# A change to a kernel

A Trainium2 kernel in Tile for eight cores. Each change is traced through the code before it is run; then its result is given, and at the end why.

## The inputs

From the reference program:

~~~python
D_MODEL = 1024
BATCH = 1
SEQ = 256
DEPTH = 2
HEAD_DIM = 64
BLK = 128
H_SB = 4
DIL_PATTERNS = ((128, 1), (512, 4), (2048, 16))
H_PER_DIL = 2
H_DIL = H_PER_DIL * len(DIL_PATTERNS)
H_SWA_Q = 6
H_SWA_KV = 2
SWA_WINDOW = 128
N_BUCKETS = 32
MAX_REL_DIST = 2048
N_SOFT_HEADS = H_DIL + H_SWA_Q
D_FF = 2816
RMS_EPS = 1e-6
ADA_CHUNKS = 9
IN_SPLITS = (H_SB * HEAD_DIM, H_SB * HEAD_DIM, H_SB * HEAD_DIM,
             H_DIL * HEAD_DIM, H_DIL * HEAD_DIM, H_DIL * HEAD_DIM,
             H_SWA_Q * HEAD_DIM, H_SWA_KV * HEAD_DIM, H_SWA_KV * HEAD_DIM,
             D_MODEL, D_MODEL, D_MODEL)
D_IN = sum(IN_SPLITS)
kernel_name = 'hybrid_sb_dilated_swa_macaron'
_drawn_inputs = setup_float32
def setup_float32(seed: int = 0) -> dict:
    key = jax.random.key(0)
    ks = jax.random.split(key, 18)
    f32 = jnp.float32
    nrm = lambda k, shape, scale: jax.random.normal(k, shape, f32) * scale
    return {
        'x': nrm(ks[0], (BATCH, SEQ, D_MODEL), 1.0),
        'c': nrm(ks[1], (BATCH, D_MODEL), 1.0),
        'w_ada': nrm(ks[2], (DEPTH, D_MODEL, ADA_CHUNKS * D_MODEL), 0.5 * D_MODEL ** -0.5),
        'b_ada': nrm(ks[3], (DEPTH, ADA_CHUNKS * D_MODEL), 0.02),
        'norm_gain': 1.0 + nrm(ks[4], (DEPTH, 3, D_MODEL), 0.05),
        'w_ffn_gate': nrm(ks[5], (DEPTH, 2, D_MODEL, D_FF), D_MODEL ** -0.5),
        'w_ffn_up': nrm(ks[6], (DEPTH, 2, D_MODEL, D_FF), D_MODEL ** -0.5),
        'w_ffn_down': nrm(ks[7], (DEPTH, 2, D_FF, D_MODEL), D_FF ** -0.5),
        'w_in': nrm(ks[8], (DEPTH, D_MODEL, D_IN), D_MODEL ** -0.5),
        'w_br_sb': nrm(ks[9], (DEPTH, H_SB * HEAD_DIM, D_MODEL), (H_SB * HEAD_DIM) ** -0.5),
        'w_br_dil': nrm(ks[10], (DEPTH, H_PER_DIL * HEAD_DIM, D_MODEL), (H_PER_DIL * HEAD_DIM) ** -0.5),
        'w_br_swa': nrm(ks[11], (DEPTH, H_SWA_Q * HEAD_DIM, D_MODEL), (H_SWA_Q * HEAD_DIM) ** -0.5),
        'w_out': nrm(ks[12], (DEPTH, D_MODEL, D_MODEL), D_MODEL ** -0.5),
        'sinks': nrm(ks[13], (DEPTH, H_SWA_Q), 0.5),
        'rel_bias': nrm(ks[14], (N_BUCKETS, N_SOFT_HEADS), 0.5),
        'final_gain': 1.0 + nrm(ks[15], (D_MODEL,), 0.05),
    }
def setup_float32(seed=0):
    import zlib
    import numpy as np
    out = dict(_drawn_inputs(seed))
    spreads = {}
    factors = {'norm_gain': 2.844, 'sinks': 8.0}
    for name, (base, spread) in spreads.items():
        noise = np.random.default_rng([zlib.crc32(name.encode()), seed]).standard_normal(out[name].shape)
        drawn = base * np.exp(spread * noise) if base else spread * noise
        out[name] = __import__('jax').numpy.asarray(drawn.astype(out[name].dtype))
    for name, factor in factors.items():
        out[name] = (out[name] * factor).astype(out[name].dtype)
    return out
def setup_inputs():
    return {k: jnp.asarray(v).astype(jnp.bfloat16) for k, v in setup_float32(0).items()}
~~~

## The kernel

This version passes the check below.

~~~python
import math
import numpy as np
import ml_dtypes
import concourse.bass as bass
from concourse import mybir
BF = mybir.dt.bfloat16
F32 = mybir.dt.float32
I32 = mybir.dt.int32
AF = mybir.ActivationFunctionType
OP = mybir.AluOpType
AX = mybir.AxisListType
G8 = [list(range(8))]
ALLC = ("core_a", "core_b", "hbm")
NEG = -1.0e9
EPS = 1e-6
ET = mybir.EngineType
ENGS = {ET.PE, ET.DVE, ET.Activation, ET.Pool, ET.SP}
FCH = (128, 128, 96)
XL = 2.2
NBANK = 6
DEP = mybir.DependencyInfo(mybir.DependencyClass.Sync, mybir.DependencyReason.DATA)
def input_shard_spec():
    return {
        "c": (None, ALLC),
        "w_ada": (None, ALLC, None),
        "w_ffn_gate": (None, None, None, ALLC),
        "w_ffn_up": (None, None, None, ALLC),
        "w_ffn_down": (None, None, ALLC, None),
    }
def _bucket(n):
    n = np.asarray(n)
    nf = np.maximum(n, 1).astype(np.float32)
    large = 16 + (np.log(nf / np.float32(16)) / np.float32(math.log(2048 / 16)) * np.float32(16)).astype(np.int32)
    return np.where(n < 16, n, np.minimum(large, 31))
def _constants():
    bf = ml_dtypes.bfloat16
    oh = np.zeros((8, 33, 4, 384), np.float32)
    flag = np.zeros((8, 128, 8), np.float32)
    for core in range(8):
        dil = core < 2
        for i in range(384):
            rel = 255 - i
            for u, g in enumerate((0, 2, 1)):
                if dil:
                    w, d = ((128, 1), (512, 4), (2048, 16))[g]
                    ok = rel >= 0 and rel % d == 0 and rel <= w
                else:
                    ok = g == 0 and 0 <= rel <= 127
                oh[core, int(_bucket(rel)) if ok else 32, u, i] = 1.0
            if rel < 1:
                oh[core, 32, 3, i] = 1.0
        flag[core, :, 0] = 0.0 if dil else -1.0e30
        flag[core, :, 1] = 1.0 if dil else 0.0
        flag[core, :, 2] = 0.0 if dil else 1.0
        flag[core, :, 3] = NEG if dil else 0.0
        flag[core, 0:64, 4] = 1.0
        flag[core, 64:128, 4] = -0.5
        flag[core, :, 5] = 0.125
        flag[core, :, 6] = 1.0
        flag[core, 0:64, 7] = 0.125
        flag[core, 64:128, 7] = 1.0
    idn = np.eye(128, dtype=np.float32)
    mats = np.stack([idn, idn[::-1]], axis=1).astype(bf)
    return oh.reshape(8, 33, 1536).astype(bf), flag, mats
def _rev(a):
    step, n = a.ap[-1]
    return bass.AP(tensor=a.tensor, offset=a.offset + (n - 1) * step, ap=[*[list(z) for z in a.ap[:-1]], [-step, n]])
def kernel(tc, ins, outs):
    nc = tc.nc
    oh_n, flag_n, mats_n = _constants()
    oh_d = nc.inline_tensor(oh_n, name="c_onehot")
    flag_d = nc.inline_tensor(flag_n, name="c_flag")
    mats_d = nc.inline_tensor(mats_n, name="c_mats")
    toep = nc.dram_tensor("toep", [1536], BF, kind="Internal")
    pid = nc.partition_id()
    sl = (pid + 6) % 8
    nt = sl // 6
    kv = sl // 3
    is7 = sl // 7
    f0 = pid * 128
    V = nc.vector
    S_ = nc.scalar
    flight, depth = [], [3]
    def load(out, in_):
        i = nc.sync.dma_start(out=out, in_=in_)
        if len(flight) >= depth[0]:
            tc.add_manual_dep(i.ins, flight[-depth[0]].ins.name, DEP, reason="pace")
        flight.append(i)
        return i
    def small(out, in_):
        nc.scalar.dma_start(out=out, in_=in_)
    with tc.sbuf_pool(name="w", bufs=1) as wp, tc.sbuf_pool(name="f", bufs=2) as fp, \
            tc.sbuf_pool(name="ad", bufs=2) as adp, tc.sbuf_pool(name="a", bufs=2) as ap, \
            tc.sbuf_pool(name="h", bufs=4) as hp, tc.psum_pool(name="ps", bufs=6) as pp, \
            tc.psum_pool(name="pb", bufs=1) as pbig, tc.manual_schedule(engines=ENGS):
        def bank(name, dt=F32):
            return pp.tile([128, 512 if dt == F32 else 1024], dt, tag="bank", name=name)
        def big(name):
            return pbig.tile([128, 1024], F32, tag="big", name=name)
        warm = wp.tile([1, 2], F32, name="warm")
        V.memset(warm[:], 0.0)
        S_.activation(warm[:, 1:2], warm[:, 0:1], AF.Tanh)
        cs = wp.tile([128, 1], BF, name="cs")
        load(cs[:], ins["c"].rearrange("o p -> p o"))
        ada = {0: adp.tile([128, 9216], BF, tag="ada", name="ada0")}
        def load_ada(l, a, b):
            for i in range(a, b):
                load(ada[l][:, i * 1024:(i + 1) * 1024], ins["w_ada"][l, :, i * 1024:(i + 1) * 1024])
        load_ada(0, 0, 2)
        mats = wp.tile([128, 2, 128], BF, name="mats")
        small(mats[:], mats_d[:])
        idn, anti = mats[:, 0, :], mats[:, 1, :]
        bad = wp.tile([72, 2, 128], BF, name="bad")
        small(bad[:], ins["b_ada"].rearrange("l (n p) -> n l p", p=128))
        gn = wp.tile([56, 128], BF, name="gn")
        small(gn[0:48, :], ins["norm_gain"].rearrange("l j (n p) -> (l j n) p", p=128))
        small(gn[48:56, :], ins["final_gain"].rearrange("(n p) -> n p", p=128))
        xo = wp.tile([128, 2, 128], BF, name="xo")
        small(xo[:], ins["x"][0].rearrange("(t p) n -> p t n", p=128)[:, :, bass.ds(f0, 128)])
        wg, wu, wd, win, wb, wo = {}, {}, {}, {}, {}, {}
        def load_gu(l, f):
            wg[l, f] = fp.tile([128, 8, 352], BF, tag="wg", name=f"wg{l}{f}")
            wu[l, f] = fp.tile([128, 8, 352], BF, tag="wu", name=f"wu{l}{f}")
            for w_, s_ in ((wg, "w_ffn_gate"), (wu, "w_ffn_up")):
                src = ins[s_][l, f].rearrange("(k p) n -> p k n", p=128)
                for a, b in ((0, 3), (3, 6), (6, 8)):
                    load(w_[l, f][:, a:b], src[:, a:b])
        def load_d(l, f):
            wd[l, f] = fp.tile([128, 3, 1024], BF, tag="wd", name=f"wd{l}{f}")
            for k in range(2):
                load(wd[l, f][:, k, :], ins["w_ffn_down"][l, f, 128 * k:128 * k + 128])
            load(wd[l, f][0:96, 2, :], ins["w_ffn_down"][l, f, 256:352])
        def load_attn(l):
            wi = ins["w_in"][l].rearrange("(k p) n -> p k n", p=128)
            w = win[l] = wp.tile([128, 8, 960], BF, name=f"win{l}")
            offs = [
                (0, sl * 64 + 1920 - nt * 1536), (64, sl * 64 + nt * 512),
                (128, kv * 64 + 2304 - nt * 1280 + is7 * 64), (192, sl * 64 + 256 + nt * 640),
                (256, pid * 64 + 1024), (320, pid * 64 + 1408),
                (384, kv * 64 + 2432 - nt * 1024 + is7 * 64), (448, sl * 64 + 512 + nt * 768), (512, pid * 64 + 1792),
            ]
            for d, o in offs:
                load(w[:, :, d:d + 64], wi[:, :, bass.ds(o, 64)])
            for b in range(3):
                for a in (0, 4):
                    load(w[:, a:a + 4, 576 + 128 * b:704 + 128 * b], wi[:, a:a + 4, bass.ds(f0 + 2560 + 1024 * b, 128)])
        def load_out(l):
            a = wb[l] = wp.tile([128, 8, 128], BF, name=f"wb{l}")
            cols = bass.ds(f0, 128)
            load(a[0:64, 0:2], ins["w_br_dil"][l].rearrange("(h d) n -> d h n", d=64)[:, :, cols])
            load(a[0:64, 2:8], ins["w_br_swa"][l].rearrange("(h d) n -> d h n", d=64)[:, :, cols])
            load(a[64:128, 2:6], ins["w_br_sb"][l].rearrange("(h d) n -> d h n", d=64)[:, :, cols])
            wo[l] = wp.tile([128, 8, 128], BF, name=f"wo{l}")
            for k in (0, 4):
                load(wo[l][:, k:k + 4], ins["w_out"][l].rearrange("(k p) n -> p k n", p=128)[:, k:k + 4, cols])
        load_gu(0, 0)
        load_d(0, 0)
        def attn_consts():
            fr = wp.tile([1, 1536], BF, name="fr")
            for g in range(4):
                pf = bank("pf")
                nc.tensor.matmul(pf[0:1, 0:384], rb[:, g:g + 1], oh[:, g * 384:(g + 1) * 384], start=True, stop=True)
                V.tensor_scalar(out=fr[:, g * 384:(g + 1) * 384], in0=pf[0:1, 0:384], scalar1=8.0, scalar2=None, op0=OP.mult)
            nc.gpsimd.dma_start(out=toep[:].unsqueeze(0), in_=fr[:])
            V.tensor_scalar(out=snf[:], in0=snk[:], scalar1=flag[:, 2:3], scalar2=flag[:, 3:4], op0=OP.mult, op1=OP.add)
            V.tensor_scalar(out=snf8[:], in0=snf[:], scalar1=8.0, scalar2=None, op0=OP.mult)
        ones_c = wp.tile([128, 1], BF, name="ones_c")
        V.memset(ones_c[:], 1.0)
        ones8 = wp.tile([8, 128], F32, name="ones8")
        V.memset(ones8[:], 1.0)
        halft = wp.tile([128, 256], F32, name="halft")
        V.memset(halft[:], 0.5)
        idf = wp.tile([128, 128], F32, name="idf")
        Fs = [wp.tile([128, 130], F32, name="F0"), wp.tile([128, 258], F32, name="F1")]
        for h in range(2):
            V.memset(Fs[h][:, 128 * (h + 1):128 * (h + 1) + 1], 1.0)
        csf = wp.tile([128, 4], F32, name="csf")
        sc = wp.tile([128, 2], BF, name="sc")
        S_.activation(csf[:, 0:1], cs[:], AF.Tanh, scale=0.5)
        V.tensor_scalar(out=csf[:, 1:2], in0=csf[:, 0:1], scalar1=0.5, scalar2=0.5, op0=OP.mult, op1=OP.add)
        V.tensor_tensor(out=csf[:, 2:3], in0=csf[:, 1:2], in1=cs[:], op=OP.mult)
        V.tensor_copy(out=sc[:, 0:1], in_=csf[:, 2:3])
        V.tensor_tensor(out=csf[:, 3:4], in0=csf[:, 2:3], in1=sc[:, 0:1], op=OP.subtract)
        V.tensor_copy(out=sc[:, 1:2], in_=csf[:, 3:4])
        flag = wp.tile([128, 8], F32, name="flag")
        rb = wp.tile([33, 4], BF, name="rb")
        oh = wp.tile([33, 1536], BF, name="oh")
        snk = wp.tile([128, 2], BF, name="snk")
        snf = wp.tile([128, 2], F32, name="snf")
        snf8 = wp.tile([128, 2], F32, name="snf8")
        Bt = wp.tile([128, 4, 256], BF, name="Bt")
        small(flag[:], flag_d[bass.ds(pid, 1)].rearrange("o p f -> (o p) f"))
        small(oh[:], oh_d[bass.ds(pid, 1)].rearrange("o p f -> (o p) f"))
        V.memset(rb[:], 0.0)
        V.memset(rb[32:33, :], NEG)
        for g, ho in enumerate(((sl + 6) % 12, pid + 4, pid + 2)):
            small(rb[0:32, g:g + 1], ins["rel_bias"][:, bass.ds(ho, 1)])
        for l in range(2):
            small(snk[:, l:l + 1], ins["sinks"][l:l + 1, bass.ds(sl % 6, 1)].broadcast_to([128, 1]))
        modf = wp.tile([128, 2, 72], F32, name="modf")
        mown = wp.tile([128, 2, 9], F32, name="mown")
        badT = wp.tile([128, 144], F32, name="badT")
        def mod_send(l, a, b):
            n = b - a
            pm = bank("pm")
            for i, c in enumerate(range(a, b)):
                nc.tensor.matmul(pm[:, 2 * i:2 * i + 2], ada[l][:, c * 128:(c + 1) * 128], sc[:], start=True, stop=True)
            ms = wp.tile([128, n], F32, name=f"ms{l}{a}")
            V.tensor_reduce(ms[:], pm[:, 0:2 * n].rearrange("p (f two) -> p f two", two=2), axis=AX.X, op=OP.add)
            mr = wp.tile([128, 8, n], F32, name=f"mr{l}{a}")
            with tc.collective(replica_groups=G8, shared_outs=[mr[:]], sems=1, stream="M") as cc:
                inc = cc.remote_dma_broadcast_einops(mr[:], ms[:], remote_sem=cc.sems[0], repeat="R p f -> S p R f")
                cc.wait_inc(cc.sems[0], inc, acquire=[mr[:]])
            return mr
        def mod_recv(mr, l, a, b):
            n = b - a
            ma = wp.tile([128, n], F32, name=f"ma{l}{a}")
            V.tensor_reduce(ma[:], mr[:].rearrange("p r f -> p f r"), axis=AX.X, op=OP.add)
            V.tensor_tensor(out=modf[:, l, a:b], in0=ma[:], in1=badT[:, l * 72 + a:l * 72 + b], op=OP.add)
            v = modf[:, l, a:b].rearrange("p (c r) -> p c r", r=8)
            V.tensor_copy(out=mown[:, l, a // 8:b // 8].unsqueeze(2), in_=v[:, :, bass.ds(pid, 1)])
        mr0 = mod_send(0, 0, 16)
        pb = bank("pb", BF)
        for l in range(2):
            nc.tensor.transpose(pb[:, l * 72:(l + 1) * 72], bad[:, l, :], idn[0:72, 0:72])
        nc.tensor.transpose(pb[:, 144:200], gn[:], idn[0:56, 0:56])
        V.tensor_copy(out=badT[:], in_=pb[:, 0:144])
        gown = wp.tile([128, 7], F32, name="gown")
        gall = wp.tile([128, 7, 8], F32, name="gall")
        V.tensor_copy(out=gall[:], in_=pb[:, 144:200].rearrange("p (a r) -> p a r", r=8))
        V.tensor_scalar(out=gown[:].unsqueeze(2), in0=gall[:, :, bass.ds(pid, 1)], scalar1=2.0, scalar2=None, op0=OP.mult)
        V.tensor_copy(out=idf[:], in_=idn)
        px = bank("px", BF)
        xs = []
        for h in range(2):
            nc.tensor.transpose(px[:, h * 128:(h + 1) * 128], xo[:, h, :], idn)
        for h in range(2):
            x0 = hp.tile([128, 128], F32, name="xT")
            V.tensor_copy(out=x0[:], in_=px[:, h * 128:(h + 1) * 128])
            xs.append(x0)
        s1 = wp.tile([128, 6], F32, name="s1")
        m2h = wp.tile([128, 6], F32, name="m2h")
        half = wp.tile([128, 3], F32, name="half")
        V.memset(half[:], 0.25)
        V.memset(half[:, 1:2], 0.5)
        def mod_own(l, a, b):
            mv = mown[:, l].rearrange("p (j t) -> p j t", t=3)
            j0, j1 = (a // 8 + 1) // 3, (b // 8 + 1) // 3
            i = slice(l * 3 + j0, l * 3 + j1)
            if j1 > j0:
                V.scalar_tensor_tensor(out=s1[:, i].unsqueeze(2), in0=mv[:, j0:j1, 1:2], scalar=1.0, in1=gown[:, i].unsqueeze(2), op0=OP.add, op1=OP.mult)
            j0, j1 = a // 24, b // 24
            i = slice(l * 3 + j0, l * 3 + j1)
            if j1 > j0:
                V.tensor_tensor(out=m2h[:, i].unsqueeze(2), in0=mv[:, j0:j1, 2:3], in1=half[:, j0:j1].unsqueeze(2), op=OP.mult)
        mod_recv(mr0, 0, 0, 16)
        mod_own(0, 0, 16)
        def st(ops, after="", out="", lat=0.0, get=0, put=0, big=0):
            return (ops.split(), after.split(), out, lat, get, put, big)
        def gather(x, pay, name, bufs, h):
            sq = hp.tile([128, 128], BF, name="sq")
            S_.activation(sq[:], x[:], AF.Square)
            W = pay.shape[-1]
            H = hp.tile([128, 8, W], BF, name=name, bufs=bufs)
            with tc.collective(replica_groups=G8, shared_outs=[H[:]], sems=1, stream=f"h{h}") as cc:
                inc = cc.remote_dma_broadcast_einops(H[:], pay[:], remote_sem=cc.sems[0], repeat="R p f -> S p R f")
                cc.wait_inc(cc.sems[0], inc, acquire=[H[:]])
            yield st("P.07 A.2", "x", "ss", lat=1.4, get=1, put=1)
            pq = bank("pq")
            nc.tensor.matmul(pq[0:1, 0:128], ones_c[:], sq[:], start=True, stop=True)
            sr = hp.tile([1, 128], F32, name="sr")
            S_.activation(sr[:], pq[0:1, 0:128], AF.Copy, bias=128 * EPS)
            ss = hp.tile([8, 128], F32, name="ss")
            with tc.collective(replica_groups=G8, shared_outs=[ss[:]], sems=1, stream=f"s{h}") as cc:
                inc = cc.remote_dma_broadcast_einops(ss[:], sr[:], remote_sem=cc.sems[0], repeat="R p f -> S (R p) f")
                cc.wait_inc(cc.sems[0], inc, acquire=[ss[:]])
            return H, ss
        def m0_col(l, jj):
            pay = hp.tile([128, 130], BF, name="pay")
            V.tensor_copy(out=pay[:, 128:130], in_=mown[:, l, 3 * jj:3 * jj + 1].broadcast_to([128, 2]))
            return pay
        def gather_h(x, pay, l, jj, h):
            i = l * 3 + jj
            V.tensor_scalar(out=pay[:, 0:128], in0=x[:], scalar1=s1[:, i:i + 1], scalar2=None, op0=OP.mult)
            return (yield from gather(x, pay, "H", 3, h))
        def col_scale(ss):
            yield st("P.1", "ss", "pc", get=1)
            pc = bank("pc")
            nc.tensor.matmul(pc[:, 0:1], ss[:], ones8[:, 0:1], start=True, stop=True)
            yield st("V.95", "pc", "rc", put=1)
            z = pc[:, 0:1]
            y = hp.tile([128, 5], F32, name="rc")
            V.tensor_scalar(out=y[:, 0:1].bitcast(I32), in0=z.bitcast(I32), scalar1=-0.5, scalar2=float(0x5F3759DF), op0=OP.mult, op1=OP.add)
            V.scalar_tensor_tensor(out=y[:, 1:2], in0=z, scalar=y[:, 0:1], in1=y[:, 0:1], op0=OP.mult, op1=OP.mult)
            V.scalar_tensor_tensor(out=y[:, 2:3], in0=y[:, 1:2], scalar=3.0, in1=y[:, 0:1], op0=OP.subtract, op1=OP.mult)
            V.scalar_tensor_tensor(out=y[:, 3:4], in0=z, scalar=y[:, 2:3], in1=y[:, 2:3], op0=OP.mult, op1=OP.mult)
            V.scalar_tensor_tensor(out=y[:, 4:5], in0=y[:, 3:4], scalar=12.0, in1=y[:, 2:3], op0=OP.subtract, op1=OP.mult)
            y = y[:, 4:5]
            return y
        def row_scale(y):
            yield st("P.25 A.16", "rc", "rs", get=1, put=1)
            pr = bank("pr")
            nc.tensor.matmul(pr[:, 0:128], y.broadcast_to([128, 128]), idf[:], start=True, stop=True)
            rs = hp.tile([128, 128], F32, name="rs")
            S_.copy(rs[:], pr[:, 0:128])
            return rs
        def residual(pz, x, i, nxt):
            pay = m0_col(*nxt) if nxt else None
            yield st("V.6 A.2", "pz", "x", put=1)
            xn = hp.tile([128, 128], F32, name="xT")
            V.scalar_tensor_tensor(out=xn[:], in0=pz[:, 0:128], scalar=m2h[:, i:i + 1], in1=x[:], op0=OP.mult, op1=OP.add)
            return xn, pay
        def bc3(rs, n, parts=128):
            return rs[0:parts].unsqueeze(1).broadcast_to([parts, n, 128])
        shared = {}
        def ffn(x, H, ss, l, f, jj, h, nxt):
            i = l * 3 + jj
            act = ap.tile([128, 3, 128], BF, name="act")
            nn = 129 if h == 0 else 128
            pgs, ts = [], {}
            def gates(c):
                n = FCH[c]
                yield st("P1.2", "H", f"g{c}", get=1)
                pg = bank("pg")
                for e, w_ in enumerate((wg[l, f], wu[l, f])):
                    for k in range(8):
                        nc.tensor.matmul(pg[0:n, 256 * e:256 * e + nn], w_[:, k, c * 128:c * 128 + n], H[:, k, 0:nn], start=(k == 0 and e == 0), stop=(k == 7 and e == 1))
                pgs.append(pg)
            def ev1(c):
                yield st("V.46 A.62" if h else "V.6 A.62", f"g{c} rs", f"e{c}", put=1)
                n, pg = FCH[c], pgs[c]
                pv = pg[0:n].rearrange("p (e f) -> p e f", e=2)
                if h == 0:
                    bc = ap.tile([128, 3], F32, name=f"bc{c}")
                    V.tensor_copy(out=bc[0:n, 0:2].unsqueeze(2), in_=pv[:, :, 128:129])
                    V.tensor_scalar(out=bc[0:n, 2:3], in0=pg[0:n, 128:129], scalar1=0.5, scalar2=None, op0=OP.mult)
                    shared[l, f, c] = bc
                bc = shared[l, f, c]
                t12 = ap.tile([128, 2, 128], F32, name="t12", bufs=3)
                V.tensor_tensor(out=t12[0:n], in0=pv[:, :, 0:128], in1=bc3(rs, 2, n), op=OP.mult)
                tb = ap.tile([128, 128], F32, name="t1b", bufs=3)
                S_.activation(tb[0:n], t12[0:n, 0], AF.Identity, bias=bc[0:n, 0:1])
                th = ap.tile([128, 128], F32, name="thf", bufs=3)
                S_.activation(th[0:n], t12[0:n, 0], AF.Tanh, bias=bc[0:n, 2:3], scale=0.5)
                ts[c] = t12, tb, th, bc
            def ev2(c):
                yield st("V.5", f"e{c}", f"a{c}")
                n = FCH[c]
                t12, tb, th, bc = ts[c]
                yy = ap.tile([128, 128], F32, name="yy")
                V.scalar_tensor_tensor(out=yy[0:n], in0=t12[0:n, 1], scalar=bc[0:n, 1:2], in1=tb[0:n], op0=OP.add, op1=OP.mult)
                V.scalar_tensor_tensor(out=act[0:n, c, :], in0=th[0:n], scalar=1.0, in1=yy[0:n], op0=OP.add, op1=OP.mult)
            pd = []
            def down(c):
                yield st("P.6", f"a{c}", f"d{c}", get=2 if c == 0 else 0)
                n = FCH[c]
                if c == 0:
                    pd.extend([bank("pda"), bank("pdb")])
                for m in range(8):
                    nc.tensor.matmul(pd[m // 4][:, m % 4 * 128:(m % 4 + 1) * 128], wd[l, f][0:n, c, m * 128:(m + 1) * 128], act[0:n, c, :], start=(c == 0 and m % 4 == 0), stop=(c == 2 and m % 4 == 3))
            yield from gates(0)
            rc = yield from col_scale(ss)
            rs = yield from row_scale(rc)
            yield from gates(1)
            yield from ev1(0)
            yield from gates(2)
            yield from ev1(1)
            yield from ev2(0)
            yield from down(0)
            yield from ev1(2)
            yield from ev2(1)
            yield from down(1)
            yield from ev2(2)
            yield from down(2)
            yield st("A.6", "d2", "D0", put=1)
            D = ap.tile([128, 8, 128], BF, name="D")
            S_.copy(D[:, 0:4].rearrange("p a b -> p (a b)"), pd[0][:])
            yield st("V.6", "d2", "D", lat=XL, put=1)
            V.tensor_copy(out=D[:, 4:8].rearrange("p a b -> p (a b)"), in_=pd[1][:])
            Rv = ap.tile([128, 8, 128], BF, name="Rv")
            with tc.collective(replica_groups=G8, shared_outs=[Rv[:]], sems=1, stream=f"h{h}") as cc:
                inc = cc.remote_dma_broadcast_einops(Rv[:], D[:], remote_sem=cc.sems[0], rearrange="R p S f -> S p R f")
                cc.wait_inc(cc.sems[0], inc, acquire=[Rv[:]])
            yield st("P.55", "D", "pz", get=1)
            pz = bank("pz")
            for r in range(8):
                nc.tensor.matmul(pz[:, 0:128], idn, Rv[:, r, :], start=(r == 0), stop=(r == 7))
            return (yield from residual(pz, x, i, nxt))
        m0b = wp.tile([128, 2, 8], BF, name="m0b")
        def v_bias(l):
            p = bank("pvb")
            for k in range(8):
                nc.tensor.matmul(p[:, 0:192], m0b[:, l, k:k + 1].broadcast_to([128, 128]), win[l][:, k, 384:576], start=(k == 0), stop=(k == 7))
            bv = wp.tile([128, 192], F32, name=f"bv{l}")
            S_.copy(bv[:], p[:, 0:192])
            return bv
        def attn(x, H, ss, l, h, nxt):
            w = win[l]
            nn = 129 if h == 0 else 128
            nk = h + 1
            wd_ = 128 * nk
            if h == 0:
                shared["K", l], shared["K2", l], shared["V", l] = [], [], []
            Ks, K2s, Vs = shared["K", l], shared["K2", l], shared["V", l]
            yield st("P.6", "H", "q2", get=1)
            pq = bank("pqk")
            pqv = pq[:, 0:387].rearrange("p (b f) -> p b f", f=129)
            def qk_mm(bs):
                for b in bs:
                    for k in range(8):
                        nc.tensor.matmul(pq[:, 129 * b:129 * b + nn], w[:, k, 128 * b:128 * b + 128], H[:, k, 0:nn], start=(k == 0 and b == 2), stop=(k == 7 and b == 1))
            qk_mm((2,))
            yield st("P1.2", "H", "q01")
            qk_mm((0, 1))
            rc = yield from col_scale(ss)
            rs = yield from row_scale(rc)
            yield st("V.5", "rs q01", "k2q")
            if h == 0:
                bq = ap.tile([128, 3], F32, name="bq")
                V.tensor_copy(out=bq[:].unsqueeze(2), in_=pqv[:, :, 128:129])
                shared["bq", l] = bq
            bq = shared["bq", l]
            qk = ap.tile([128, 3, 128], F32, name="qkf")
            qkb = hp.tile([128, 3, 128], BF, name="qkb")
            V.tensor_tensor(out=qk[:, 2], in0=pqv[:, 2, 0:128], in1=rs[:], op=OP.mult)
            V.tensor_scalar(out=qkb[:, 2], in0=qk[:, 2], scalar1=bq[:, 2:3], scalar2=None, op0=OP.add)
            V.tensor_tensor(out=qk[:, 0:2], in0=pqv[:, 0:2, 0:128], in1=bc3(rs, 2), op=OP.mult)
            yield st("A.35", "k2q", "qkA", put=1)
            S_.activation(qkb[:, 0], qk[:, 0], AF.Identity, bias=bq[:, 0:1])
            V.tensor_scalar(out=qkb[:, 1], in0=qk[:, 1], scalar1=bq[:, 1:2], scalar2=None, op0=OP.add)
            if h == 0:
                yield st("P.8 A.2", "H", "bv", get=1, put=1)
                shared["bv", l] = v_bias(l)
            bv = shared["bv", l]
            yield st("P.8", "H", "pv", get=1)
            pv = bank("pv")
            for k in range(8):
                nc.tensor.matmul(pv[:, 0:192], H[:, k, 0:128], w[:, k, 384:576], start=(k == 0), stop=(k == 7))
            yield st("P.06 A.2", "k2q", "k2", get=1, put=1)
            pk = bank("pk")
            nc.tensor.matmul(pk[0:64, 0:128], idn[:, 64:128], qkb[:, 2, :], start=True, stop=True)
            k2 = hp.tile([64, 128], BF, name="k2")
            S_.copy(k2[:], pk[0:64, 0:128])
            Ks.append(qkb)
            K2s.append(k2)
            yield st("P.6", "k2 qkA", "S", big=1)
            Sb = big("S")
            Sv = Sb[:].rearrange("p (g f) -> p g f", g=4)
            for e in range(2):
                nc.tensor.matmul(Sv[:, 2 * e:2 * e + 2, 0:wd_], anti, Bt[:, 2 * e:2 * e + 2, 256 - wd_:256], start=True, stop=False)
            for g, lo in ((2, 64), (3, 64), (0, 0), (1, 0)):
                for c in range(nk):
                    lh = qkb[lo:lo + 64, 0, :] if g != 1 else qkb[0:64, 2, :]
                    rh = Ks[c][lo:lo + 64, 1, :] if g != 1 else K2s[c][:]
                    nc.tensor.matmul(Sv[:, g, 128 * c:128 * c + 128], lh, rh, start=False, stop=(c == nk - 1 and g in (1, 3)))
            yield st("V.9" if h else "V.5", "S", "mx")
            mx = ap.tile([128, 4], F32, name="mx")
            V.tensor_reduce(mx[:, 0:1], Sv[:, 0:3, 0:wd_], axis=AX.XY, op=OP.max)
            V.tensor_scalar(out=mx[:, 1:2], in0=mx[:, 0:1], scalar1=snf8[:, l:l + 1], scalar2=-0.125, op0=OP.max, op1=OP.mult)
            u = ap.tile([128, 256], F32, name="u")
            S_.activation(u[:, 0:wd_], Sv[:, 3, 0:wd_], AF.Tanh, scale=-0.0625)
            yield st("A.95" if h else "A.7", "mx", "ex", big=-1)
            P = ap.tile([128, 4, 256], BF, name="P")
            den = ap.tile([128, 4], F32, name="den")
            S_.activation(P[:, 0:3, 0:wd_], Sv[:, 0:3, 0:wd_], AF.Exp, bias=mx[:, 1:2], scale=0.125, accum_out=den[:, 0:1])
            S_.activation(den[:, 1:2], snf[:, l:l + 1], AF.Exp, bias=mx[:, 1:2])
            yield st("V.26", "pv", "V", put=1)
            Vt = hp.tile([128, 192], BF, name="Vt")
            V.scalar_tensor_tensor(out=Vt[:], in0=pv[:, 0:192], scalar=rc, in1=bv[:], op0=OP.mult, op1=OP.add)
            Vs.append(Vt)
            yield st("V1.0" if h else "V.6", "mx", "sb")
            V.tensor_scalar(out=u[:, 0:wd_], in0=u[:, 0:wd_], scalar1=1.0, scalar2=None, op0=OP.add)
            F = Fs[h]
            V.tensor_tensor_scan(_rev(F[:, 0:wd_]), _rev(u[:, 0:wd_]), halft[:, 0:wd_], 1.0, OP.mult, OP.mult)
            V.scalar_tensor_tensor(out=P[:, 3, 0:wd_], in0=u[:, 0:wd_], scalar=2.0, in1=F[:, 1:wd_ + 1], op0=OP.subtract, op1=OP.mult)
            yield st("V.45", "ex", "dg")
            V.tensor_tensor(out=den[:, 2:3], in0=den[:, 0:1], in1=den[:, 1:2], op=OP.add)
            V.reciprocal(den[:, 3:4], den[:, 2:3])
            dg = ap.tile([128, 128], BF, name="dg")
            V.tensor_scalar(out=dg[:], in0=idn, scalar1=den[:, 3:4], scalar2=None, op0=OP.mult)
            yield st("P1.8", "H", "pgt", get=1)
            pgt = bank("pgt")
            for b in range(3):
                for k in range(8):
                    nc.tensor.matmul(pgt[:, 129 * b:129 * b + nn], w[:, k, 576 + 128 * b:704 + 128 * b], H[:, k, 0:nn], start=(k == 0 and b == 0), stop=(k == 7 and b == 2))
            pgv = pgt[:, 0:387].rearrange("p (b f) -> p b f", f=129)
            yield st("P.25", "sb dg", "ptb", get=1)
            pts = [None, bank("ptb")]
            def trans(gs):
                for g in gs:
                    for c in range(nk):
                        o = ((g % 2) * nk + c) * 128
                        nc.tensor.matmul(pts[g // 2][:, o:o + 128], P[:, g, c * 128:(c + 1) * 128], idn if g == 3 else dg[:], start=True, stop=True)
            PT = ap.tile([128, 4, 2, 128], BF, name="PT")
            trans((3, 2))
            yield st("A.5" if h else "A.3", "ptb", "PTb", put=1)
            S_.copy(PT[:, 2:4, 0:nk, :], pts[1][:, 0:256 * nk].rearrange("p (g c f) -> p g c f", g=2, c=nk))
            yield st("P.25", "dg", "pta", get=1)
            pts[0] = bank("pta")
            trans((0, 1))
            yield st("V.6" if h else "V.35", "pta", "PTa", put=1)
            V.tensor_copy(out=PT[:, 0:2, 0:nk, :], in_=pts[0][:, 0:256 * nk].rearrange("p (g c f) -> p g c f", g=2, c=nk))
            yield st("P.5" if h else "P.3", "PTa PTb V", "po", get=1)
            po = bank("po")
            for c in range(nk):
                nc.tensor.matmul(po[64:128, 0:128], Vs[c][:, 64:128], PT[:, 3, c, :], start=(c == 0), stop=(c == nk - 1))
            for g, vs in ((2, 1), (0, 0), (1, 2)):
                for c in range(nk):
                    nc.tensor.matmul(po[0:64, 0:128], Vs[c][:, 64 * vs:64 * vs + 64], PT[:, g, c, :], start=(g == 2 and c == 0), stop=(g == 1 and c == nk - 1))
            yield st("A.2", "po", "oT", lat=XL, put=1)
            oT = ap.tile([128, 128], BF, name="oT")
            S_.activation(oT[:], po[:, 0:128], AF.Copy, scale=flag[:, 4:5])
            O = ap.tile([128, 8, 128], BF, name="O")
            with tc.collective(replica_groups=G8, shared_outs=[O[:]], sems=1, stream=f"h{h}") as cc:
                inc = cc.remote_dma_broadcast_einops(O[:], oT[:], remote_sem=cc.sems[0], repeat="R p f -> S p R f")
                cc.wait_inc(cc.sems[0], inc, acquire=[O[:]])
            yield st("V.55 A.9", "pgt rs", "tg", put=1)
            if h == 0:
                gb = ap.tile([128, 3], F32, name="gb")
                V.tensor_scalar(out=gb[:].unsqueeze(2), in0=pgv[:, :, 128:129], scalar1=0.5, scalar2=None, op0=OP.mult)
                shared["gb", l] = gb
            gb = shared["gb", l]
            tg = ap.tile([128, 3, 128], F32, name="tg")
            V.tensor_tensor(out=tg[:], in0=pgv[:, :, 0:128], in1=bc3(rs, 3), op=OP.mult)
            for b in range(3):
                S_.activation(tg[:, b, :], tg[:, b, :], AF.Tanh, bias=gb[:, b:b + 1], scale=0.5)
            yield st("P.9", "oT", "br", get=2)
            A = wb[l]
            pbr = bank("pbr")
            pbs = bank("pbs")
            for r in range(2, 6):
                nc.tensor.matmul(pbs[:, 0:128], A[64:128, r, :], O[64:128, r, :], start=(r == 2), stop=(r == 5))
            for b, rr in ((0, (0, 1)), (1, (2, 3, 4, 5, 6, 7))):
                for r in rr:
                    nc.tensor.matmul(pbr[:, b * 128:(b + 1) * 128], A[0:64, r, :], O[0:64, r, :], start=(r == 0), stop=(r == 7))
            yield st("V1.1", "br tg", "mg", lat=XL, put=2)
            prod = ap.tile([128, 3, 128], F32, name="prod")
            V.scalar_tensor_tensor(out=prod[:, 0], in0=tg[:, 0], scalar=1.0, in1=pbs[:, 0:128], op0=OP.add, op1=OP.mult)
            V.scalar_tensor_tensor(out=prod[:, 1:3].rearrange("p b f -> p (b f)"), in0=tg[:, 1:3].rearrange("p b f -> p (b f)"), scalar=1.0, in1=pbr[:, 0:256], op0=OP.add, op1=OP.mult)
            mg = ap.tile([128, 128], BF, name="mg")
            V.tensor_tensor(out=prod[:, 0, :], in0=prod[:, 0, :], in1=prod[:, 1, :], op=OP.add)
            V.tensor_tensor(out=mg[:], in0=prod[:, 0, :], in1=prod[:, 2, :], op=OP.add)
            M = ap.tile([128, 8, 128], BF, name="M")
            with tc.collective(replica_groups=G8, shared_outs=[M[:]], sems=1, stream=f"h{h}") as cc:
                inc = cc.remote_dma_broadcast_einops(M[:], mg[:], remote_sem=cc.sems[0], repeat="R p f -> S p R f")
                cc.wait_inc(cc.sems[0], inc, acquire=[M[:]])
            yield st("P.55", "mg", "pz", get=1)
            pz = bank("pz")
            for k in range(8):
                nc.tensor.matmul(pz[:, 0:128], wo[l][:, k, :], M[:, k, :], start=(k == 0), stop=(k == 7))
            return (yield from residual(pz, x, l * 3 + 1, nxt))
        def final(x, h):
            y = hp.tile([128, 128], BF, name="y")
            V.tensor_scalar(out=y[:], in0=x[:], scalar1=gown[:, 6:7], scalar2=None, op0=OP.mult)
            yield st("P.1 V.2", "x", "yt", get=1, put=1)
            py = bank("py", BF)
            nc.tensor.transpose(py[:, 0:128], y[:], idn)
            yt = hp.tile([128, 128], BF, name="yt")
            V.tensor_copy(out=yt[:], in_=py[:, 0:128])
            Y, ss = yield from gather(x, yt, "Y", 2, h)
            rc = yield from col_scale(ss)
            yield st("V.7", "rc", "out")
            ot = hp.tile([128, 8, 128], BF, name="ot", bufs=2)
            V.tensor_scalar(out=ot[:, 0:4], in0=Y[:, 0:4], scalar1=rc, scalar2=None, op0=OP.mult)
            S_.activation(ot[:, 4:8], Y[:, 4:8], AF.Copy, scale=rc)
            nc.sync.dma_start(out=outs[0][0, h * 128:(h + 1) * 128, :], in_=ot[:].rearrange("p r f -> p (r f)"))
        mrs = {}
        def send(l, a, b):
            yield st(f"P{(b - a) * 0.027:.2f} V.2", "", f"M{l}{a}", lat=XL, get=1, put=1)
            mrs[l, a] = mod_send(l, a, b)
        def recv(l, a, b):
            yield st("V.5" if b - a < 30 else "V1.2", f"M{l}{a}", f"mod{l}{a}")
            mod_recv(mrs[l, a], l, a, b)
            mod_own(l, a, b)
            if a <= 24 < b:
                V.tensor_copy(out=m0b[:, l, :], in_=modf[:, l, 24:32])
        def net(h):
            x = xs[h]
            pay = m0_col(0, 0)
            yield st("V.3 A.2", "", "x")
            H, ss = yield from gather_h(x, pay, 0, 0, h)
            for l in range(2):
                x, pay = yield from ffn(x, H, ss, l, 0, 0, h, (l, 1))
                H, ss = yield from gather_h(x, pay, l, 1, h)
                x, pay = yield from attn(x, H, ss, l, h, (l, 2))
                H, ss = yield from gather_h(x, pay, l, 2, h)
                x, pay = yield from ffn(x, H, ss, l, 1, 2, h, (1, 0) if l == 0 else None)
                if l == 0:
                    H, ss = yield from gather_h(x, pay, 1, 0, h)
            yield from final(x, h)
        def consts():
            yield st("P.8 V1.5", "", "con", get=1, put=1)
            attn_consts()
        def table():
            nc.gpsimd.dma_start(out=Bt[:], in_=bass.AP(tensor=toep, offset=0, ap=[[1, 128], [384, 4], [1, 256]]))
            yield from ()
        def last_third():
            yield from send(0, 48, 72)
        def weights(l, f):
            load_gu(l, f)
            load_d(l, f)
            if f == 0:
                load_attn(1)
                load_out(1)
            yield from ()
        beside = {
            (0, 0, "pc"): consts,
            (0, 0, "d0"): lambda: send(0, 16, 48),
            (0, 0, "D0"): table,
            (0, 0, "pz"): lambda: recv(0, 16, 48),
            (1, 0, "pz"): lambda: weights(1, 0),
            (0, 1, "ptb"): last_third,
            (0, 1, "pz"): lambda: recv(0, 48, 72),
            (1, 1, "pz"): lambda: send(1, 0, 72),
            (0, 2, "pz"): lambda: recv(1, 0, 72),
            (1, 2, "pz"): lambda: weights(1, 1),
        }
        def placed(h):
            stage = -1
            for d in net(h):
                if (h, stage, d[2]) in beside:
                    yield from beside[h, stage, d[2]]()
                stage += d[2] == "x"
                yield d
        load_ada(0, 2, 6)
        load_attn(0)
        load_out(0)
        load_ada(0, 6, 9)
        load_gu(0, 1)
        load_d(0, 1)
        ada[1] = adp.tile([128, 9216], BF, tag="ada", name="ada1")
        load_ada(1, 0, 9)
        live, bigs, now = 0, 0, 0.0
        done = [{}, {}]
        free = {"P": 0.0, "V": 0.0, "A": 0.0}
        gens = [placed(0), placed(1)]
        nxt = [next(g) for g in gens]
        cnt = [{}, {}]
        while any(nxt):
            best = None
            for h in range(2):
                if nxt[h] is None:
                    continue
                ops, after, out, lat, get, put, bg = nxt[h]
                if live + get > NBANK or (bg > 0 and bigs):
                    continue
                if h == 1 and out[0] != "M" and cnt[0].get(out, 0) <= cnt[1].get(out, 0):
                    continue
                t0 = max([free[ops[0][0]]] + [done[h].get(a, done[1 - h].get(a, 0.0) if a[0] == "M" else 0.0) for a in after])
                key = (t0, h)
                if best is None or key < best[0]:
                    best = (key, h)
            assert best is not None, (nxt, live, bigs)
            (t0, _), h = best
            ops, after, out, lat, get, put, bg = nxt[h]
            live += get - put
            bigs += bg
            t = t0
            for o in ops:
                t = max(t, free[o[0]]) + float(o[1:])
                free[o[0]] = t
                t += 0.15
            done[h][out] = t + lat
            if out == "x":
                done[h]["H"] = t + XL
            nxt[h] = next(gens[h], None)
            cnt[h][out] = cnt[h].get(out, 0) + 1
~~~

## The check

Each version is built for the chip and then run in the instruction-level simulator with its race detector on. The run must end, and the outputs must be finite and agree with the reference within bounds. A version can fail by a data race, a semaphore race, a deadlock, NaN or inf, wrong values, a read of memory that it has not written, or a refusal by the build. The simulator fills memory that was never written with NaN and refuses most reads of bytes that still belong to an earlier tile. Tile gives a tile its slot at its first write; tiles of one tag take their slots in the order in which the code first writes them, while other ready work may be reordered; a deadlock over slots is found when the kernel is built. The race detector takes semaphore waits and drains, with what follows from them, as order. Queue order serves between TensorE's matmuls and transposes, except in the row-tile case below; on another engine it does not order a compute instruction's write after an earlier compute instruction's read, whatever the distance. It also counts as data races, when nothing orders them, two engines on one PSUM bank and 32-partition quadrant, reads included; two matmuls from different row tiles of one tiling mode into one bank and quadrant; and two Pool instructions in which different Q7 cores both read or both write the same 16 partitions, the cores being counted from each operand's start partition. A wait on an engine's compute instruction covers its earlier compute instructions. Most reads of SBUF or PSUM bytes last written under another tensor's name are refused, padding included.

## Change 1, to the kernel above

~~~diff
--- before.py
+++ after.py
@@ -155,13 +155,12 @@
                 load(wo[l][:, k:k + 4], ins["w_out"][l].rearrange("(k p) n -> p k n", p=128)[:, k:k + 4, cols])
         load_gu(0, 0)
         load_d(0, 0)
+        fr = wp.tile([1, 1536], BF, name="fr")
         def attn_consts():
-            fr = wp.tile([1, 1536], BF, name="fr")
             for g in range(4):
                 pf = bank("pf")
                 nc.tensor.matmul(pf[0:1, 0:384], rb[:, g:g + 1], oh[:, g * 384:(g + 1) * 384], start=True, stop=True)
                 V.tensor_scalar(out=fr[:, g * 384:(g + 1) * 384], in0=pf[0:1, 0:384], scalar1=8.0, scalar2=None, op0=OP.mult)
-            nc.gpsimd.dma_start(out=toep[:].unsqueeze(0), in_=fr[:])
             V.tensor_scalar(out=snf[:], in0=snk[:], scalar1=flag[:, 2:3], scalar2=flag[:, 3:4], op0=OP.mult, op1=OP.add)
             V.tensor_scalar(out=snf8[:], in0=snf[:], scalar1=8.0, scalar2=None, op0=OP.mult)
         ones_c = wp.tile([128, 1], BF, name="ones_c")
@@ -260,35 +259,30 @@
         def gather(x, pay, name, bufs, h):
             sq = hp.tile([128, 128], BF, name="sq")
             S_.activation(sq[:], x[:], AF.Square)
+            yield st("P.07 V.07", "x", "H", lat=XL, get=1, put=1)
             W = pay.shape[-1]
+            pq = bank("pq")
+            nc.tensor.matmul(pq[:, 0:1], sq[:], ones_c[:], start=True, stop=True)
+            V.tensor_scalar(out=pay[:, W - 2:W].bitcast(F32), in0=pq[:, 0:1], scalar1=128 * EPS, scalar2=None, op0=OP.add)
             H = hp.tile([128, 8, W], BF, name=name, bufs=bufs)
             with tc.collective(replica_groups=G8, shared_outs=[H[:]], sems=1, stream=f"h{h}") as cc:
                 inc = cc.remote_dma_broadcast_einops(H[:], pay[:], remote_sem=cc.sems[0], repeat="R p f -> S p R f")
                 cc.wait_inc(cc.sems[0], inc, acquire=[H[:]])
-            yield st("P.07 A.2", "x", "ss", lat=1.4, get=1, put=1)
-            pq = bank("pq")
-            nc.tensor.matmul(pq[0:1, 0:128], ones_c[:], sq[:], start=True, stop=True)
-            sr = hp.tile([1, 128], F32, name="sr")
-            S_.activation(sr[:], pq[0:1, 0:128], AF.Copy, bias=128 * EPS)
-            ss = hp.tile([8, 128], F32, name="ss")
-            with tc.collective(replica_groups=G8, shared_outs=[ss[:]], sems=1, stream=f"s{h}") as cc:
-                inc = cc.remote_dma_broadcast_einops(ss[:], sr[:], remote_sem=cc.sems[0], repeat="R p f -> S (R p) f")
-                cc.wait_inc(cc.sems[0], inc, acquire=[ss[:]])
-            return H, ss
+            return H
         def m0_col(l, jj):
-            pay = hp.tile([128, 130], BF, name="pay")
+            pay = hp.tile([128, 132], BF, name="pay")
             V.tensor_copy(out=pay[:, 128:130], in_=mown[:, l, 3 * jj:3 * jj + 1].broadcast_to([128, 2]))
             return pay
         def gather_h(x, pay, l, jj, h):
             i = l * 3 + jj
             V.tensor_scalar(out=pay[:, 0:128], in0=x[:], scalar1=s1[:, i:i + 1], scalar2=None, op0=OP.mult)
             return (yield from gather(x, pay, "H", 3, h))
-        def col_scale(ss):
-            yield st("P.1", "ss", "pc", get=1)
-            pc = bank("pc")
-            nc.tensor.matmul(pc[:, 0:1], ss[:], ones8[:, 0:1], start=True, stop=True)
-            yield st("V.95", "pc", "rc", put=1)
-            z = pc[:, 0:1]
+        def col_scale(H):
+            yield st("V1.1", "H", "rc")
+            z = hp.tile([128, 1], F32, name="z")
+            W = H.shape[-1]
+            V.tensor_reduce(z[:], H[:, :, W - 2:W].bitcast(F32).rearrange("p r o -> p (r o)"), axis=AX.X, op=OP.add)
+            z = z[:]
             y = hp.tile([128, 5], F32, name="rc")
             V.tensor_scalar(out=y[:, 0:1].bitcast(I32), in0=z.bitcast(I32), scalar1=-0.5, scalar2=float(0x5F3759DF), op0=OP.mult, op1=OP.add)
             V.scalar_tensor_tensor(out=y[:, 1:2], in0=z, scalar=y[:, 0:1], in1=y[:, 0:1], op0=OP.mult, op1=OP.mult)
@@ -313,7 +307,7 @@
         def bc3(rs, n, parts=128):
             return rs[0:parts].unsqueeze(1).broadcast_to([parts, n, 128])
         shared = {}
-        def ffn(x, H, ss, l, f, jj, h, nxt):
+        def ffn(x, H, l, f, jj, h, nxt):
             i = l * 3 + jj
             act = ap.tile([128, 3, 128], BF, name="act")
             nn = 129 if h == 0 else 128
@@ -358,8 +352,8 @@
                     pd.extend([bank("pda"), bank("pdb")])
                 for m in range(8):
                     nc.tensor.matmul(pd[m // 4][:, m % 4 * 128:(m % 4 + 1) * 128], wd[l, f][0:n, c, m * 128:(m + 1) * 128], act[0:n, c, :], start=(c == 0 and m % 4 == 0), stop=(c == 2 and m % 4 == 3))
+            rc = yield from col_scale(H)
             yield from gates(0)
-            rc = yield from col_scale(ss)
             rs = yield from row_scale(rc)
             yield from gates(1)
             yield from ev1(0)
@@ -394,7 +388,7 @@
             bv = wp.tile([128, 192], F32, name=f"bv{l}")
             S_.copy(bv[:], p[:, 0:192])
             return bv
-        def attn(x, H, ss, l, h, nxt):
+        def attn(x, H, l, h, nxt):
             w = win[l]
             nn = 129 if h == 0 else 128
             nk = h + 1
@@ -402,6 +396,7 @@
             if h == 0:
                 shared["K", l], shared["K2", l], shared["V", l] = [], [], []
             Ks, K2s, Vs = shared["K", l], shared["K2", l], shared["V", l]
+            rc = yield from col_scale(H)
             yield st("P.6", "H", "q2", get=1)
             pq = bank("pqk")
             pqv = pq[:, 0:387].rearrange("p (b f) -> p b f", f=129)
@@ -412,7 +407,6 @@
             qk_mm((2,))
             yield st("P1.2", "H", "q01")
             qk_mm((0, 1))
-            rc = yield from col_scale(ss)
             rs = yield from row_scale(rc)
             yield st("V.5", "rs q01", "k2q")
             if h == 0:
@@ -555,14 +549,14 @@
             yield st("P.1 V.2", "x", "yt", get=1, put=1)
             py = bank("py", BF)
             nc.tensor.transpose(py[:, 0:128], y[:], idn)
-            yt = hp.tile([128, 128], BF, name="yt")
-            V.tensor_copy(out=yt[:], in_=py[:, 0:128])
-            Y, ss = yield from gather(x, yt, "Y", 2, h)
-            rc = yield from col_scale(ss)
+            yt = hp.tile([128, 130], BF, name="yt")
+            V.tensor_copy(out=yt[:, 0:128], in_=py[:, 0:128])
+            Y = yield from gather(x, yt, "Y", 2, h)
+            rc = yield from col_scale(Y)
             yield st("V.7", "rc", "out")
             ot = hp.tile([128, 8, 128], BF, name="ot", bufs=2)
-            V.tensor_scalar(out=ot[:, 0:4], in0=Y[:, 0:4], scalar1=rc, scalar2=None, op0=OP.mult)
-            S_.activation(ot[:, 4:8], Y[:, 4:8], AF.Copy, scale=rc)
+            V.tensor_scalar(out=ot[:, 0:4], in0=Y[:, 0:4, 0:128], scalar1=rc, scalar2=None, op0=OP.mult)
+            S_.activation(ot[:, 4:8], Y[:, 4:8, 0:128], AF.Copy, scale=rc)
             nc.sync.dma_start(out=outs[0][0, h * 128:(h + 1) * 128, :], in_=ot[:].rearrange("p r f -> p (r f)"))
         mrs = {}
         def send(l, a, b):
@@ -578,19 +572,22 @@
             x = xs[h]
             pay = m0_col(0, 0)
             yield st("V.3 A.2", "", "x")
-            H, ss = yield from gather_h(x, pay, 0, 0, h)
+            H = yield from gather_h(x, pay, 0, 0, h)
             for l in range(2):
-                x, pay = yield from ffn(x, H, ss, l, 0, 0, h, (l, 1))
-                H, ss = yield from gather_h(x, pay, l, 1, h)
-                x, pay = yield from attn(x, H, ss, l, h, (l, 2))
-                H, ss = yield from gather_h(x, pay, l, 2, h)
-                x, pay = yield from ffn(x, H, ss, l, 1, 2, h, (1, 0) if l == 0 else None)
+                x, pay = yield from ffn(x, H, l, 0, 0, h, (l, 1))
+                H = yield from gather_h(x, pay, l, 1, h)
+                x, pay = yield from attn(x, H, l, h, (l, 2))
+                H = yield from gather_h(x, pay, l, 2, h)
+                x, pay = yield from ffn(x, H, l, 1, 2, h, (1, 0) if l == 0 else None)
                 if l == 0:
-                    H, ss = yield from gather_h(x, pay, 1, 0, h)
+                    H = yield from gather_h(x, pay, 1, 0, h)
             yield from final(x, h)
         def consts():
             yield st("P.8 V1.5", "", "con", get=1, put=1)
             attn_consts()
+        def toep_store():
+            nc.gpsimd.dma_start(out=toep[:].unsqueeze(0), in_=fr[:])
+            yield from ()
         def table():
             nc.gpsimd.dma_start(out=Bt[:], in_=bass.AP(tensor=toep, offset=0, ap=[[1, 128], [384, 4], [1, 256]]))
             yield from ()
@@ -604,7 +601,8 @@
                 load_out(1)
             yield from ()
         beside = {
-            (0, 0, "pc"): consts,
+            (0, 0, "rc"): consts,
+            (0, 0, "rs"): toep_store,
             (0, 0, "d0"): lambda: send(0, 16, 48),
             (0, 0, "D0"): table,
             (0, 0, "pz"): lambda: recv(0, 16, 48),
@@ -661,7 +659,5 @@
                 free[o[0]] = t
                 t += 0.15
             done[h][out] = t + lat
-            if out == "x":
-                done[h]["H"] = t + XL
             nxt[h] = next(gens[h], None)
             cnt[h][out] = cnt[h].get(out, 0) + 1
~~~

### Trace

1. The diff in order.
 - `fr` is created outside `attn_consts`, and the store to `toep` leaves that function.
 - `gather`: the `ss` collective and tiles `sr`, `ss` go. The token sum becomes `pq[:, 0:1]`, is written as F32 into the last two BF columns of `pay`, and travels in the H collective, now after a yield with `out="H"`.
 - `pay` grows from 130 to 132 columns.
 - `col_scale` takes H, drops bank `pc`, and reduces eight F32 values into a new tile `z`.
 - `ffn` and `attn` call `col_scale` first.
 - `yt` grows to 130 columns; `ot` reads `Y[..., 0:128]`.
 - `net` loses `ss`; `toep_store` is added.
 - `beside` keys: `"pc"` becomes `"rc"`, and `"rs"` is new.
 - The driver no longer sets `done[h]["H"]` on `x`.

2. `fr`. Is it written before it is read? Key `(0, 0, "rc")` yields `con` ahead of net's `rc`; resuming it runs `attn_consts`, whose four passes write columns 0:384, 384:768, 768:1152 and 1152:1536. The rc code and `gates(0)` follow, and only on reaching `rs` does `toep_store` issue the DMA. `table` runs at `D0`, later still, so write `fr`, store `toep`, read `toep` keeps its sequence, both DMAs through gpsimd as before. Stage is 0 at each of these keys because the first `x` raised it from -1. The name `fr` has one tile in a one-buffer pool, so no slot is contested.

3. The new matmul: `nc.tensor.matmul(pq[:, 0:1], sq[:], ones_c[:], ...)`. `sq` is [128 features, 128 tokens] as stationary operand, `ones_c` is [128,1] moving. By the Trainium skill's TensorE page the product is `lhsT.T @ rhs`, so partition t holds the feature sum of token t. The old form had tokens along the free axis; `col_scale` then turned them onto partitions. Orientation agrees. Adding 128·EPS on each of eight cores gives 1024·EPS in total, as before.

4. The packed write. `pay[:, 130:132].bitcast(F32)` starts at byte 260, a multiple of 4; for `yt`, columns 128:130 start at byte 256. The operand becomes [128,1] F32, equal to `pq[:, 0:1]`. VectorE may read PSUM and write SBUF. Are all 132 columns written? `m0_col` writes 128:130, `gather_h` 0:128, this line 130:132. For `yt`, the copy writes 0:128 and this line 128:130. No unwritten byte is sent. The DMA is traced after all three writes, so it depends on them.

5. The packed read. H is [128,8,132] with a 264-byte block per rank; column 130 of rank r is at byte 264r+260: 260, 1316 for r=4, 2108 for r=7, all aligned and inside 2112 bytes. For Y the block is 260 bytes and the value sits at 260r+256, also aligned, ending at 2080. `p r o -> p (r o)` with o=1 gives [128,8], reduced on X into `z` [128,1]. Partition p of each rank block is token p, matching the sender. The whole tile is received under the H name. Can the model columns be disturbed? Matmuls read at most `0:129`, so the packed columns never enter a product; the last `ot` lines read `0:128`.

6. F32 halves moved as BF. The low half of an F32 sum is an arbitrary 16-bit word, and about one in 256 looks like a bf16 NaN or inf. Does any arithmetic interpret it as bf16? Only the collective's copy moves it, BF to BF with no cast, and each reader uses the F32 view. Whether a copy is checked for finite content is not decided by the printed lines; the Trainium skill does not say either. This remains a small residual.

7. `col_scale` arithmetic. `z` now lies in SBUF and is read both as I32 and F32, as the PSUM operand was. In `scalar_tensor_tensor` the inputs `z` and `y` both start at partition 0, so the two-quadrant warning on the VectorE page does not apply. The chain through y0..y4 is same-engine read after write; Tile supplies those waits. `z` and `rc` have four buffers; `rc` lives to `Vt` in attention, with one use per half, so at most two are live.

8. Bank count. Before, `pc` took one bank at `pc` and returned it at `rc`; both entries are gone. `gather` takes and returns one within its step. FFN per half: g0 1, rs transient 2, g1 2, e0 1, g2 2, e1 1, d0 3, e2 2, D0 1, D 0. Maximum 3, and 3+3 equals 6. Attention peaks at 2 after `pgt`, `ptb`. `live` returns to zero, so the assertion finds a candidate: half 0 can always proceed even with half 1 holding three. `big` accounting is untouched, and half 1 reaches `S` only after half 0's `ex`.

9. Slots of H, three buffers over both halves. Sequence H(0,0), H(1,0), H(0,1), then H(1,1) takes the slot of H(0,0), whose last readers are half 0's gate matmuls and the V reduction. Those were traced before half 0 reached its next gather. Could half 0 run far ahead? The driver picks by earliest `t0`, and both halves share P and V times, which keeps them near each other. The later emission of the H send only moves its slot claim later.

10. Driver bookkeeping. `done[h]["H"]` now comes from `out="H"` with `lat=XL`, so `rc`, `g0`, `q2` still find it. Half 1's count rule for `H` is met once half 0 has passed its own `H`. `"V1.1"` and `"P.07 V.07"` parse. No remaining key names `pc`, and no caller still passes `ss`.

11. Semaphores and removed waits. With the `s{h}` stream goes its wait on `ss`; the only reader of `ss` went with it. The H collective keeps its own `cc.sems[0]` and `acquire=[H[:]]`, which now covers the sums too. Each gather has one send and one wait on stream `h{h}`, in the same traced sequence on all cores.

12. Space. H grows by 3·32 bytes, Y by 2·32, `pay` and `yt` by little, `z` is small; four `sr` and four `ss` tiles of 512 bytes go. The total falls.

13. Weighing. No race, cycle or shape fault follows from the lines. The riskiest access is the F32 read of the last two BF columns of H; it is closed by the aligned write in `gather` before the send and by `acquire=[H[:]]`. The residual is a finite check on copied bf16 patterns. The forecast is a pass.

Verdict before the run: it passes the check (chance of passing: 72 in 100).

### Result

The version produced NaN or inf.

~~~text
concourse.bass_interp.WorkerFailure: Worker process crashed during simulation: 1 (exit code 1), 3 (exit code 1), 5 (exit code 1)
Worker 1 raised bass_rust.NonfiniteError: pay_297 has 1 nan elements, 0.005918560606060606%
(The other workers' errors are in this exception's `raised`, and on stderr.)
~~~

## Trying a fix

Step 6 named this fault. Worker 1's `pay_297` has 1 NaN among 128·132 = 16896 BF elements, the printed 0.005918560606060606%; likely a low half of the F32 sum. The other workers' errors are not printed. The repair must send the sum as finite BF numbers: rounded value plus remainder.

~~~diff
--- before.py
+++ after.py
@@ -264,5 +264,8 @@
             pq = bank("pq")
             nc.tensor.matmul(pq[:, 0:1], sq[:], ones_c[:], start=True, stop=True)
-            V.tensor_scalar(out=pay[:, W - 2:W].bitcast(F32), in0=pq[:, 0:1], scalar1=128 * EPS, scalar2=None, op0=OP.add)
+            sf = hp.tile([128, 1], F32, name="sf")
+            V.tensor_scalar(out=sf[:], in0=pq[:, 0:1], scalar1=128 * EPS, scalar2=None, op0=OP.add)
+            V.tensor_copy(out=pay[:, W - 2:W - 1], in_=sf[:])
+            V.tensor_tensor(out=pay[:, W - 1:W], in0=sf[:], in1=pay[:, W - 2:W - 1], op=OP.subtract)
             H = hp.tile([128, 8, W], BF, name=name, bufs=bufs)
             with tc.collective(replica_groups=G8, shared_outs=[H[:]], sems=1, stream=f"h{h}") as cc:
@@ -282,5 +285,5 @@
             z = hp.tile([128, 1], F32, name="z")
             W = H.shape[-1]
-            V.tensor_reduce(z[:], H[:, :, W - 2:W].bitcast(F32).rearrange("p r o -> p (r o)"), axis=AX.X, op=OP.add)
+            V.tensor_reduce(z[:], H[:, :, W - 2:W], axis=AX.XY, op=OP.add)
             z = z[:]
             y = hp.tile([128, 5], F32, name="rc")
~~~

Both packed columns now hold finite BF values, in `pay` and in `yt`, since both pass through `gather`. Their sum keeps about 16 significant bits, enough for BF outputs, and `col_scale` adds all sixteen values into an F32 `z`. The new `sf` tiles are tiny, and no bank or collective is added. The remaining risks are a fault hidden by the early stop, such as a race from the new order, and the reduction's precision over BF input. Chance of passing: 85 in 100.

The patched version passed the check.

The run confirms that the finite rounded value and remainder clear the check with no second fault behind it; the patched version was not run on a chip. The patch cures the fault and keeps the packed collective, but gives up the exact F32 sum for about 16 significant bits. The first cause overstates "must send the sum as finite BF numbers": a separate F32 tile, as `sr` was, could carry it too. `gather` serves both `pay` and `yt`, so no other place that writes the sum needs mending.

## Why change 1 failed

The rule, that the finite content of `pay` is judged in bfloat16, the type in which the tile is declared and sent, even if no arithmetic reads the two halves so, follows from the message: its share counts bfloat16 elements. About one arbitrary 16-bit word in 256 has all eight bfloat16 exponent bits set. In the original kernel `sr` and `ss` were F32 tiles, which protected the sums. On a chip the sums would arrive intact, and only the checker objects.

The trace in hindsight. Step 6 asked the right question and left it at "This remains a small residual". It gave the rate but never multiplied it. A core makes six H gathers per half and one Y gather, 14 in all over two halves, so 14 × 128 = 1792 words per core and 14336 over eight cores, or about 56 expected hits. Given any check of bfloat16 content, the failure was near certain.

The step also called the finite check undecided, although the check lists NaN or inf as a failure apart from its demand for finite outputs; a tile declared `BF` holding such words was the obvious candidate. Step 13 repeated the error: it named the F32 read as the riskiest access, and kept the finite check as a mere residual. The alignment and `acquire=[H[:]]` it cites do close that read, but they govern address and order, not the bit pattern. The other counts hold: the banks in step 8, the byte offsets in step 5 and the space in step 12. The patched version leaves the shapes of `pay`, `yt`, `H` and `Y` and the packed columns' offsets as they were, and changes what the two columns hold and how they are written and reduced.

To carry over. When a change bitcasts float32 values into a bfloat16 tile, multiply the number of low halves by about 1/256 and ask whether the simulator judges the tile for NaN as bfloat16, even if no instruction computes with those halves as bfloat16.
